# A change to a kernel

A Trainium2 kernel in Tile. Each change is traced through the code before it is run; then its result is given, and at the end why.

## The inputs

From the reference program:

~~~python
D_MODEL = 2048
BATCH = 1
SEQ = 256
DEPTH = 2
N_MEM = 256
N_MIXERS = 2
N_DIFF_LAYERS = (DEPTH + 1) // 2
N_MLA_LAYERS = DEPTH // 2
ROPE_THETA = 500000.0
Q_BLOCK = 128
EPS = 1e-6
DA_HEAD_DIM = 128
DA_HEADS = D_MODEL // (2 * DA_HEAD_DIM)
DA_ROT = DA_HEAD_DIM // 4
MLA_NOPE = 128
MLA_ROPE = 64
MLA_V = 128
MLA_HEADS = D_MODEL // MLA_V
MLA_Q_LORA = D_MODEL // 4
MLA_KV_LORA = D_MODEL // 4
CA_HEADS = 4
CA_HEAD_DIM = 128
D_FF = 4 * D_MODEL
kernel_name = "hybrid_diffattn_mla_memxattn_sqrelu"
_drawn_inputs = setup_inputs
def setup_inputs(seed: int = 0) -> dict:
    key = jax.random.key(seed)
    ks = jax.random.split(key, 22)
    D = D_MODEL
    return {
        "x": _normal(ks[0], (BATCH, SEQ, D), 1.0),
        "mem": _normal(ks[1], (BATCH, N_MEM, D), 1.0),
        "positions": jnp.broadcast_to(jnp.arange(SEQ, dtype=jnp.int32), (BATCH, SEQ)),
        "attn_norm": _gain(ks[2], (DEPTH, D)),
        "cross_norm": _gain(ks[3], (DEPTH, D)),
        "mlp_norm": _gain(ks[4], (DEPTH, D)),
        "mem_norm": _gain(ks[5], (D,)),
        "final_norm": _gain(ks[6], (D,)),
        "da_wqkv": _normal(ks[7], (N_DIFF_LAYERS, D, 3 * D), D ** -0.5),
        "da_lambda": _normal(ks[8], (N_DIFF_LAYERS, 4, DA_HEAD_DIM), 0.1),
        "da_subln": _gain(ks[9], (N_DIFF_LAYERS, 2 * DA_HEAD_DIM)),
        "da_wo": _normal(ks[10], (N_DIFF_LAYERS, D, D), D ** -0.5),
        "mla_wdown": _normal(ks[11], (N_MLA_LAYERS, D, MLA_Q_LORA + MLA_KV_LORA + MLA_ROPE), D ** -0.5),
        "mla_q_norm": _gain(ks[12], (N_MLA_LAYERS, MLA_Q_LORA)),
        "mla_kv_norm": _gain(ks[13], (N_MLA_LAYERS, MLA_KV_LORA)),
        "mla_wuq": _normal(ks[14], (N_MLA_LAYERS, MLA_Q_LORA, MLA_HEADS * (MLA_NOPE + MLA_ROPE)), MLA_Q_LORA ** -0.5),
        "mla_wukv": _normal(ks[15], (N_MLA_LAYERS, MLA_KV_LORA, MLA_HEADS * (MLA_NOPE + MLA_V)), MLA_KV_LORA ** -0.5),
        "mla_wo": _normal(ks[16], (N_MLA_LAYERS, MLA_HEADS * MLA_V, D), (MLA_HEADS * MLA_V) ** -0.5),
        "ca_wq": _normal(ks[17], (DEPTH, D, CA_HEADS * CA_HEAD_DIM), D ** -0.5),
        "ca_wkv": _normal(ks[18], (DEPTH, D, 2 * CA_HEADS * CA_HEAD_DIM), D ** -0.5),
        "ca_wo": _normal(ks[19], (DEPTH, CA_HEADS * CA_HEAD_DIM, D), (CA_HEADS * CA_HEAD_DIM) ** -0.5),
        "mlp_wup": _normal(ks[20], (DEPTH, D, D_FF), D ** -0.5),
        "mlp_wdown": _normal(ks[21], (DEPTH, D_FF, D), D_FF ** -0.5),
    }
def setup_inputs(seed=0):
    import zlib
    import numpy as np
    out = dict(_drawn_inputs(seed))
    spreads = {}
    factors = {'cross_norm': 8.0,
     'mlp_norm': 2.703,
     'mem_norm': 8.0,
     'final_norm': 2.789,
     'da_subln': 3.83,
     'mla_q_norm': 8.0,
     'mla_kv_norm': 8.0}
    for name, (base, spread) in spreads.items():
        noise = np.random.default_rng([zlib.crc32(name.encode()), seed]).standard_normal(out[name].shape)
        drawn = base * np.exp(spread * noise) if base else spread * noise
        out[name] = __import__('jax').numpy.asarray(drawn.astype(out[name].dtype))
    for name, factor in factors.items():
        out[name] = (out[name] * factor).astype(out[name].dtype)
    return out
~~~

## The kernel

This version passes the check below. Parts that the changes do not touch are left out, as marked.

~~~python
import math
from contextlib import ExitStack
import numpy as np
import concourse.bass as bass
import concourse.tile as tile
from concourse import mybir
from concourse._compat import with_exitstack
F32 = mybir.dt.float32
F32R = mybir.dt.float32r
I32 = mybir.dt.int32
AF = mybir.ActivationFunctionType
ALU = mybir.AluOpType
AX = mybir.AxisListType
P = 128
D = 2048
S = 256
NT = 2
# ... lines 18 to 23 stand in the diff
SC_MLA = 1.0 / math.sqrt(192)
SC_CA = 1.0 / math.sqrt(128)
DA_ROT, MLA_ROPE = 32, 64
NF = DA_ROT // 2 + MLA_ROPE // 2
G_ATTN, G_CROSS, G_MLP, G_MEM, G_Q, G_KV, G_SUB, NG = 0, 32, 64, 96, 112, 116, 120, 122
C_ID, C_MASK, C_FREQ, NC_ = 0, 128, 256, 256 + NF
@with_exitstack
def trunk(ctx, tc, x, xT, mem, memT, positions, gcols, gfinal, lam_vecs, consts, W, out):
    nc = tc.nc
    def pool(name, bufs, space=None):
# ... lines 34 to 40 stand in the diff
    small = pool("small", 6)
    ps_mm = pool("ps_mm", 4, bass.MemoryType.PSUM)
    ps_ax = pool("ps_ax", 4, bass.MemoryType.PSUM)
    serial = [0]
    def nm(s):
        serial[0] += 1
        return f"{s}_{serial[0]}"
    def unit():
        return units.tile([P, 2, 4, S], F32R, tag="unit", name=nm("unit"))
    def half_unit():
        return units.tile([P, 2, 2, S], F32R, tag="half", name=nm("half"), bufs=3)
# ... lines 52 to 57 stand in the diff
        tc.keep_in_program_order(nc.sync.dma_start(dst, src))
    stream = []
    def raw_tile():
        return wraw.tile([P, 4 * CH], F32, tag="raw", name=nm("raw"))
    def split_weights(src, width, pieces=2, loads=1):
        raw = raw_tile()
        n = 4 * width
        m = n // loads
        for i in range(loads):
            load(raw[:, i * m : (i + 1) * m], src[:, i * m : (i + 1) * m])
        m = n // pieces
        halves = []
        for i in range(pieces):
            at = i * m % (n // 2)
            if at == 0:
                halves.append([whalf.tile([P, 2 * CH], F32R, tag=tag, name=nm(tag)) for tag in ("whi", "wlo")])
# ... lines 74 to 79 left out
    ready = []
# ... lines 81 to 95 left out
    def matmul_chunk(acts, width=CH, turns=False):
        ps = [bank("mm") for _ in range(NT)]
        n = len(acts)
        def part(u, h, hi, lo, t):
            o = ps[t][:, :width]
            a = acts[u]
            for k in range(2):
                kk = 2 * h + k
                first = u == 0 and kk == 0
                last = u == n - 1 and kk == 3
                ah = a[:, 0, kk, t * P : (t + 1) * P]
# ... lines 107 to 129 stand in the diff
    lamv = work.tile([P, 4, P], F32, tag="ev", name="lamv", bufs=3)
    xs = [keep.tile([P, D], F32, name=f"x{t}") for t in range(NT)]
    ident = const[:, C_ID : C_ID + P]
    identr = keep.tile([P, P], F32R, name="identr")
    maskr = keep.tile([P, P], F32R, name="maskr")
    mhalf = keep.tile([P, 1], F32, name="mhalf")
    nc.vector.memset(mhalf, -0.5)
    def split(dst, t, src):
        n = src.shape[1]
        hi = dst[:, 0, :n, t * P : (t + 1) * P]
        nc.scalar.copy(hi, src)
        nc.vector.tensor_tensor(dst[:, 1, :n, t * P : (t + 1) * P], src, f32(hi), ALU.subtract)
    def scaled(src, cols):
        tmp = work.tile([P, 4, P], F32, tag="xg", name=nm("xg"))
        nc.vector.tensor_tensor(tmp, src, cols.unsqueeze(2).broadcast_to([P, 4, P]), ALU.mult)
# ... lines 145 to 154 stand in the diff
            for i in (k, k + 1):
                raw, hi, gain = rows[:, i], dst[:, 0, i], g[:, gcol + 4 * u + i : gcol + 4 * u + i + 1]
                nc.scalar.activation(hi, raw, AF.Copy, scale=gain)
                nc.vector.scalar_tensor_tensor(dst[:, 1, i], raw, gain, f32(hi), ALU.mult, ALU.subtract)
        return dst
    def sum_squares(acc, src):
        junk = work.tile([P, CH], mybir.dt.bfloat16, tag="junk", name=nm("junk"), bufs=1)
        nc.scalar.activation(junk[:, : src.shape[1]], src, AF.Square, accum_out=acc)
    def rsqrt_mean(ss, n, count, extra=None):
        r = small.tile([P, 4], F32, tag="rs", name=nm("rs"))
        nc.vector.tensor_scalar(r[:, :n], ss, 1.0 / count, EPS, ALU.mult, ALU.add)
        nc.gpsimd.tensor_tensor(r[:, :n], r[:, :n], mhalf.broadcast_to([P, n]), ALU.pow)
        return r
    def row_norm(ss, count):
        tot = small.tile([P, 1], F32, tag="tot", name=nm("tot"))
        nc.vector.tensor_reduce(tot, ss, AX.X, ALU.add)
        return rsqrt_mean(tot, 1, count)
    def times(r, c, keep_name):
        o = small.tile([P, 1], F32, tag="times", name=nm(keep_name))
        nc.vector.tensor_scalar(o, r, c, None, ALU.mult)
        return o
    class Stream:
        def __init__(self, gcol):
            self.gcol = gcol
# ... lines 179 to 190 stand in the diff
    def add_residual(t, c, ps):
        xc = xs[t][:, c * CH : (c + 1) * CH]
        nc.vector.tensor_tensor(xc, xc, ps, ALU.add)
    def evacuate(ps, scale):
        e = work.tile([P, CH], F32, tag="ev", name=nm("ev"), bufs=3)
        nc.scalar.activation(e[:, : ps.shape[1]], ps, AF.Copy, scale=scale)
        return e
    def rope(view, cos, sin, heads, half):
        a, b = view[:, :, 0:half], view[:, :, half : 2 * half]
        c = cos.unsqueeze(1).broadcast_to([P, heads, half])
        s = sin.unsqueeze(1).broadcast_to([P, heads, half])
        m = [work.tile([P, heads, half], F32, tag=f"rope{i}", name=nm("rope"), padded_shape=[P, 4, 32], bufs=1) for i in range(2)]
        n = [work.tile([P, heads, half], F32, tag=f"rope{i + 2}", name=nm("rope"), padded_shape=[P, 4, 32], bufs=1) for i in range(2)]
        e = nc.gpsimd
        e.tensor_tensor(m[0], a, c, ALU.mult)
        e.tensor_tensor(m[1], b, s, ALU.mult)
        e.tensor_tensor(n[0], b, c, ALU.mult)
# ... lines 208 to 219 stand in the diff
        nc.scalar.activation(hi, ps, AF.Copy, scale=scale)
        nc.vector.scalar_tensor_tensor(lo, ps, scale, f32(hi), ALU.mult, ALU.subtract)
    def val(v, half, kb, lo, n):
        return v[:, half, 2 * kb : 2 * kb + 2, :].rearrange("p a b -> p (a b)")[:, lo : lo + n]
    def softmax(sb, n):
        w = CH // n
        nmax = small.tile([P, 4], F32, tag="nmax", name=nm("nmax"))
        ssum = small.tile([P, 4], F32, tag="ssum", name=nm("ssum"))
        pr = work.tile([P, CH], F32, tag="p", name=nm("p"), bufs=3)
        nc.vector.tensor_reduce(nmax[:, :n], sb.rearrange("p (n k) -> p n k", n=n), AX.X, ALU.max, negate=True)
        for i in range(n):
            nc.scalar.activation(
                pr[:, i * w : (i + 1) * w], sb[:, i * w : (i + 1) * w], AF.Exp,
                bias=nmax[:, i : i + 1], accum_out=ssum[:, i : i + 1],
            )
        rs = small.tile([P, 4], F32, tag="rsum", name=nm("rsum"))
        nc.vector.reciprocal(rs[:, :n], ssum[:, :n])
# ... lines 237 to 243 stand in the diff
        return o
    def scores(sb, blocks, nk, t, causal):
        m = len(blocks)
# ... lines 247 to 253 stand in the diff
                qs = slice(t * P, (t + 1) * P)
# ... lines 255 to 271 stand in the diff
                at = (2 * p - heads[0]) * nb
                src = pt[:, at : at + 2 * nb].rearrange("p (h b) q -> p h b q", b=nb)
# ... lines 274 to 335 stand in the diff
            r = rsqrt_mean(ss, 2, S)
            os = work.tile([P, CH], F32, tag="p", name=nm("os"), bufs=3)
            nc.vector.tensor_tensor(
# ... lines 339 to 345 stand in the diff
        plan.extend((name, 4 * c + g, CH) for c in range(4))
    plan_k("da_wqkv", 24)
    for gi in range(1, 4):
        plan_rows("da_wo", gi - 1)
        if gi < 3:
            plan_k("da_wqkv", 12, start=12 * (gi + 1))
    plan_k("ca_wkv0", 4)
    plan_rows("da_wo", 3)
    def plan_cross(l):
        plan_k(f"ca_wq{l}", 4)
# ... lines 356 to 366 stand in the diff
    plan_k("mla_wdown_end", 4, 320)
    def plan_mla(gi):
        plan.append(("mla_uq_rope", gi, 256))
        plan.append(("mla_uq", gi, CH))
        plan.append(("mla_ukv", 2 * gi, CH))
        plan.append(("mla_ukv", 2 * gi + 1, CH))
    plan_mla(0)
    plan_mla(1)
    for gi in range(1, 4):
        plan_rows("mla_wo", gi - 1)
# ... lines 377 to 388 left out
    for _ in range(WARM):
        nc.tensor.matmul(idle, blank[:, :P], blank, start=True, stop=True)
    acts = []
# ... lines 392 to 398 left out
    cos = keep.tile([P, NT, NF], F32, name="cos")
    sin = keep.tile([P, NT, NF], F32, name="sin")
# ... lines 401 to 404 left out
    coef = keep.tile([P, 4], F32, name="coef")
# ... lines 406 to 414 left out
        norm.rstd = [row_norm(norm.ss[t], D)[:, 0:1] for t in range(NT)]
# ... lines 416 to 444 left out
    def mem_norm():
        for t in range(NT):
            ss = small.tile([P, 4], F32, tag="ss", name=nm("ss"))
            for c in range(4):
                mt = work.tile([P, CH], F32, tag="xg", name=nm("memrow"), padded_shape=[P, 4 * P])
                load(mt, mem[t * P : (t + 1) * P, c * CH : (c + 1) * CH])
                sum_squares(ss[:, c : c + 1], mt)
            r = row_norm(ss, D)
            k = keep.tile([P, 1], F32, name=nm("memr"))
            nc.vector.tensor_copy(k, r[:, 0:1])
            mem_rstd.append(k)
    def keep2(rs, scale, tag):
        o = []
        for t in range(NT):
            k = small.tile([P, 1], F32, tag=tag, name=nm(tag), bufs=4)
            nc.vector.tensor_scalar(k, rs[t], scale, None, ALU.mult)
# ... lines 461 to 467 stand in the diff
        return mk
    def mem_values(m):
        mv = unit()
        ps = matmul_chunk(m, turns=True)
        for t in range(NT):
            values(ps[t], t, mem_rstd[t], mv)
        return mv
    def project_out(acts_o, gcol):
        nxt = Stream(gcol)
# ... lines 477 to 482 left out
    def project_group(o, nxt=None, each=None):
        for c in range(4):
            ps = matmul_chunk([o])
            if each:
                each(c)
            for t in range(NT):
                add_residual(t, c, ps[t])
                if nxt:
                    nxt.feed(c, t, ps[t])
    def attention(project, attend, mid, gcol):
        held = project(0)
# ... lines 494 to 500 stand in the diff
            if gi < 3:
                held = project(gi + 1)
            mid(gi)
            last = o
        mk = mem_keys(m)
        nxt = Stream(gcol)
        project_group(last, nxt)
        return nxt, m, mk
# ... lines 509 to 520 stand in the diff
        rstd = keep2(norm.rstd, 1.0, "r1")
# ... lines 522 to 535 stand in the diff
                ps = matmul_chunk(hid[b], turns=nxt is not None and c == 3)
                for t in range(NT):
# ... lines 538 to 557 stand in the diff
                da_scales.append(keep2(norm.rstd, SC_DA, "rq"))
                da_scales.append(keep2(norm.rstd, 1.0, "r1"))
                tables()
            r = da_scales[i]
            for t in range(NT):
                heads_T(ps[t], t, r[t], dst, (cos[:, t, :hd], sin[:, t, :hd], 4, hd))
        ps = matmul_chunk(acts)
        for t in range(NT):
            values(ps[t], t, da_scales[1][t], v)
        return q, k, v
# ... lines 568 to 574 stand in the diff
    norm = mlp(0, norm, G_ATTN + 16)
# ... lines 576 to 594 stand in the diff
    eq, ekv = latent_rows(), latent_rows()
    ps = matmul_chunk(acts, LAT)
    latent_piece(eq, 0, ps, 0, LAT)
# ... lines 598 to 645 stand in the diff
        return qr, q, k, v
    def attend_latent(held, o):
        qr, q, k, v = held
        attend4(
            lambda h, nk: [
# ... lines 651 to 657 stand in the diff
    down = mlp(1, norm, None)
    gf = f32(unit()).rearrange("p a b c -> p (a b c)")
    load(gf, gfinal)
    ss = [small.tile([P, 4], F32, tag="ss", name=nm("ss")) for _ in range(NT)]
    def finish(c, t, ps):
        cc = slice(c * CH, (c + 1) * CH)
        sum_squares(ss[t][:, c : c + 1], xs[t][:, cc])
        if c < 3:
            nc.gpsimd.tensor_tensor(xs[t][:, cc], xs[t][:, cc], gf[:, cc], ALU.mult)
            return
        r = row_norm(ss[t], D)
        for i in (3, 0, 1, 2):
            cc = slice(i * CH, (i + 1) * CH)
            y = xs[t][:, cc]
            if i == 3:
                nc.vector.scalar_tensor_tensor(y, y, r[:, 0:1], gf[:, cc], ALU.mult, ALU.mult)
            elif i == 2:
                nc.vector.tensor_scalar(y, y, r[:, 0:1], None, ALU.mult)
# ... lines 676 to 682 stand in the diff
    K, N = w.shape
    a = w.reshape(K // CH, 4, P, N // width, width)
# ... lines 685 to 691 stand in the diff
    x = f["x"][0]
    mem = f["mem"][0]
    a["x"] = np.ascontiguousarray(x)
    a["mem"] = np.ascontiguousarray(mem)
    a["xT"] = np.ascontiguousarray(x.T.reshape(16, P, S).transpose(1, 0, 2))
    a["memT"] = np.ascontiguousarray(mem.T.reshape(16, P, S).transpose(1, 0, 2))
    a["positions"] = np.ascontiguousarray(f["positions"][0].reshape(NT, P).T)
    gains = [f["attn_norm"], f["cross_norm"], f["mlp_norm"], f["mem_norm"], f["mla_q_norm"], f["mla_kv_norm"], f["da_subln"]]
    a["gcols"] = np.ascontiguousarray(np.concatenate([v.reshape(-1) for v in gains]).reshape(NG, P).T)
    a["gfinal"] = np.ascontiguousarray(np.broadcast_to(f["final_norm"][None, :], (P, D)))
# ... lines 702 to 719 left out
    w["mla_uq_rope"] = _pack(uq, (h[:, None] * 192 + 128 + d[None, :64]).reshape(-1), 256)
    kcols = (h[:, None] * 256 + d[None, :]).reshape(4, CH)
    w["mla_ukv"] = _pack(f["mla_wukv"][0], np.concatenate([np.concatenate([kcols[i], kcols[i] + P]) for i in range(4)]))
    w["mla_wo"] = _pack(f["mla_wo"][0])
    for l in range(2):
        w[f"ca_wq{l}"] = _pack(f["ca_wq"][l])
        w[f"ca_wkv{l}"] = _pack(f["ca_wkv"][l])
        w[f"ca_wo{l}"] = _pack(f["ca_wo"][l])
        w[f"mlp_wup{l}"] = _pack(f["mlp_wup"][l])
        w[f"mlp_wdown{l}"] = _pack_down(f["mlp_wdown"][l])
# ... lines 730 to 736 stand in the diff
        return nc.dram_tensor(f"in_{name}_dram", v.shape, mybir.dt.from_np(v.dtype), kind="ExternalInput").ap()
# ... lines 738 to 744 stand in the diff
    from concourse.bass_utils import run_bass_kernel_spmd
    nc, arrays = build(*_layout(inputs))
    r = run_bass_kernel_spmd(nc, [arrays], core_ids=[0])
    return r.results[0]["out_0_dram"].reshape(1, S, D)
~~~

## The check

Each version is built for the chip and then run in the instruction-level simulator with its race detector on. The run must end, and the outputs must be finite and agree with the reference within bounds. A version can fail by a data race, a semaphore race, a deadlock, NaN or inf, wrong values, a read of memory that it has not written, or a refusal by the build. The simulator fills memory that was never written with NaN and refuses most reads of bytes that still belong to an earlier tile. Tile gives a tile its slot at its first write; tiles of one tag take their slots in the order in which the code first writes them, while other ready work may be reordered; a deadlock over slots is found when the kernel is built.

## Change 1, to the kernel above

~~~diff
--- before.py
+++ after.py
@@ -18,6 +18,9 @@
 CH = 512
 EPS = 1e-6
 WARM = 16
+RAWS = 4
+MLP_BLOCKS = 4
+T_EV, T_TURN, T_ROT, T_SM, T_SQ, T_ADD, T_NORM = 2.6, 2.6, 9.0, 6.5, 4.4, 2.2, 4.5
 NEG = -1.0e30
 LAMBDA_INIT = 0.8 - 0.6 * math.exp(-0.3 * 0)
 SC_DA = 1.0 / math.sqrt(128)
@@ -34,7 +37,7 @@
         kw = {"space": space} if space else {}
         return ctx.enter_context(tc.tile_pool(name=name, bufs=bufs, **kw))
     keep = pool("keep", 1)
-    wraw = pool("wraw", 3)
+    wraw = pool("wraw", RAWS)
     whalf = pool("whalf", 4)
     units = pool("units", 10)
     work = pool("work", 2)
@@ -52,6 +55,74 @@
     def bank(tag="ax"):
         p = ps_mm if tag == "mm" else ps_ax
         return p.tile([P, CH], F32, tag=tag, name=nm(tag))
+    clock = [0.0]
+    side = []
+    free_banks = [4]
+    class Task:
+        def __init__(self, gen):
+            self.gen = gen
+            self.done = False
+            self.waits = None
+            self.ready = clock[0]
+            self.serial = serial[0]
+            side.append(self)
+            self.step()
+        def step(self):
+            try:
+                d = next(self.gen)
+            except StopIteration:
+                self.done = True
+                side.remove(self)
+                return
+            if isinstance(d, Task):
+                self.waits = d
+            else:
+                self.waits = None
+                self.ready = clock[0] + d
+        def due(self):
+            if self.waits is not None:
+                if not self.waits.done:
+                    return math.inf
+                self.waits = None
+                self.ready = clock[0]
+            return self.ready
+    def pump():
+        while True:
+            now = [t for t in side if t.due() <= clock[0]]
+            if not now:
+                return
+            min(now, key=lambda t: (t.ready, t.serial)).step()
+    def need(tasks):
+        for task in tasks:
+            while not task.done:
+                nxt = min(side, key=lambda t: (t.due(), t.serial))
+                clock[0] = max(clock[0], nxt.due())
+                nxt.step()
+    class Held:
+        def __init__(self, tile):
+            self.tile = tile
+            self.tasks = []
+        def run(self, gen):
+            self.tasks.append(Task(gen))
+            return self
+        def __getitem__(self, i):
+            return self.tile[i]
+    def side_bank():
+        while not free_banks[0]:
+            yield 0.5
+        free_banks[0] -= 1
+        return bank()
+    def give_back():
+        free_banks[0] += 1
+    def mmul(o, stationary, moving, start, stop):
+        n = 1
+        for d in moving.shape[1:]:
+            n *= d
+        clock[0] += max(0.11, n / 2400 + 0.0133)
+        return nc.tensor.matmul(o, stationary, moving, start=start, stop=stop)
+    def flip(o, src):
+        clock[0] += 0.109
+        nc.tensor.transpose(o, src, ident)
     def f32(ap):
         return ap.bitcast(F32)
     def load(dst, src):
@@ -107,23 +178,29 @@
                 al = a[:, 1, kk, t * P : (t + 1) * P]
                 wh = hi[:, k * width : (k + 1) * width]
                 wl = lo[:, k * width : (k + 1) * width]
-                nc.tensor.matmul(o, ah, wh, start=first, stop=False)
-                nc.tensor.matmul(o, ah, wl, start=False, stop=False)
-                nc.tensor.matmul(o, al, wh, start=False, stop=last)
+                mmul(o, ah, wh, first, False)
+                mmul(o, ah, wl, False, False)
+                mmul(o, al, wh, False, last)
+            pump()
+        def ready_unit(u):
+            need(acts[u].tasks)
         for u in range(n - 2 if turns else n):
             for h, (hi, lo) in enumerate(take()):
+                ready_unit(u)
                 for t in range(NT):
                     part(u, h, hi, lo, t)
         if turns:
             parts = [(u, h, *w) for u in (n - 2, n - 1) for h, w in enumerate(take())]
+            for u in (n - 2, n - 1):
+                ready_unit(u)
             for t in range(NT):
                 for p in parts:
                     part(*p, t)
         return ps
     def mm3(o, sh, sl, mh, ml, start, stop):
-        nc.tensor.matmul(o, sh, mh, start=start, stop=False)
-        nc.tensor.matmul(o, sh, ml, start=False, stop=False)
-        nc.tensor.matmul(o, sl, mh, start=False, stop=stop)
+        mmul(o, sh, mh, start, False)
+        mmul(o, sh, ml, False, False)
+        mmul(o, sl, mh, False, stop)
     const = keep.tile([P, NC_], F32, name="const")
     g = keep.tile([P, NG], F32, name="g")
     pos = keep.tile([P, NT], I32, name="pos")
@@ -145,10 +222,10 @@
         return tmp
     def transpose4(src, pt):
         for k in range(4):
-            nc.tensor.transpose(pt[:, k * P : (k + 1) * P], src[:, k * P : (k + 1) * P], ident)
+            flip(pt[:, k * P : (k + 1) * P], src[:, k * P : (k + 1) * P])
         return pt.rearrange("p (k t) -> p k t", k=4)
     def given_unit(src, u, gcol):
-        dst = unit()
+        dst = Held(unit())
         rows = raw_tile().rearrange("p (k t) -> p k t", t=S)
         for k in (0, 2):
             load(rows[:, k : k + 2], src[:, 4 * u + k : 4 * u + k + 2, :])
@@ -179,12 +256,16 @@
             self.units = {}
             self.ss = [small.tile([P, 4], F32, tag="ss", name=nm("ss")) for _ in range(NT)]
         def feed(self, c, t, ps):
+            if c not in self.units:
+                self.units[c] = Held(unit())
             xc = xs[t][:, c * CH : (c + 1) * CH]
-            if c not in self.units:
-                self.units[c] = unit()
-            pt = transpose4(xc, ps)
-            split(self.units[c], t, scaled(pt, g[:, self.gcol + 4 * c : self.gcol + 4 * c + 4]))
-            sum_squares(self.ss[t][:, c : c + 1], xc)
+            def task():
+                sum_squares(self.ss[t][:, c : c + 1], xc)
+                yield T_ADD
+                pt = transpose4(xc, ps)
+                split(self.units[c], t, scaled(pt, g[:, self.gcol + 4 * c : self.gcol + 4 * c + 4]))
+                yield T_TURN
+            self.units[c].run(task())
         def done(self):
             self.rstd = [row_norm(self.ss[t], D)[:, 0:1] for t in range(NT)]
             return [self.units[c] for c in range(4)]
@@ -208,12 +289,21 @@
         e.tensor_tensor(n[1], a, s, ALU.mult)
         e.tensor_tensor(a, m[0], m[1], ALU.subtract)
         e.tensor_tensor(b, n[0], n[1], ALU.add)
-    def heads_T(ps, t, scale, dst, rot=None):
-        e = evacuate(ps, scale)
-        if rot:
-            cos, sin, heads, half = rot
-            rope(e.rearrange("p (h d) -> p h d", h=heads), cos, sin, heads, half)
-        split(dst, t, transpose4(e, ps))
+    def heads_T(ps, t, scale, dst, rot=None, spare=False):
+        def task():
+            e = evacuate(ps, scale)
+            if rot:
+                cos, sin, heads, half = rot
+                rope(e.rearrange("p (h d) -> p h d", h=heads), cos, sin, heads, half)
+            yield T_ROT if rot else T_EV
+            b = ps
+            if spare:
+                b = yield from side_bank()
+            split(dst, t, transpose4(e, b))
+            if spare:
+                give_back()
+            yield T_TURN
+        dst.run(task())
     def values(ps, t, scale, dst):
         hi = dst[:, 0, 2 * t : 2 * t + 2, :].rearrange("p a b -> p (a b)")
         lo = dst[:, 1, 2 * t : 2 * t + 2, :].rearrange("p a b -> p (a b)")
@@ -237,7 +327,7 @@
         return pr, rs
     def prob_T(src, n, pt):
         for i in range(n):
-            nc.tensor.transpose(pt[:, i * P : (i + 1) * P], src[:, i * P : (i + 1) * P], ident)
+            flip(pt[:, i * P : (i + 1) * P], src[:, i * P : (i + 1) * P])
         o = work.tile([P, 2, CH], F32R, tag="pT", name=nm("pT"), padded_shape=[P, 2, 4 * S])
         nc.scalar.copy(o[:, 0, : n * P], pt[:, : n * P])
         nc.vector.tensor_tensor(o[:, 1, : n * P], pt[:, : n * P], f32(o[:, 0, : n * P]), ALU.subtract)
@@ -247,7 +337,7 @@
         view = sb[:, : m * nk].rearrange("p (m k) -> p m k", m=m)
         masked = causal and nk == P
         if masked:
-            nc.tensor.matmul(view, identr, maskr.unsqueeze(1).broadcast_to([P, m, P]), start=True, stop=False)
+            mmul(view, identr, maskr.unsqueeze(1).broadcast_to([P, m, P]), True, False)
         for b, pairs in enumerate(blocks):
             n = len(pairs)
             for i, (q, qi, mh, ml) in enumerate(pairs):
@@ -255,17 +345,18 @@
                 end = b == m - 1 if masked else not causal
                 mm3(view[:, b], q[:, 0, qi, qs], q[:, 1, qi, qs], mh, ml, i == 0 and not masked, i == n - 1 and end)
             if causal and not masked:
-                nc.tensor.matmul(view[:, b, t * P :], identr, maskr, start=False, stop=True)
-    def attend4(score_pairs, v, dst, causal):
+                mmul(view[:, b, t * P :], identr, maskr, False, True)
+    def attend4(score_pairs, inputs, v, dst, causal):
         pTs = [work.tile([P, 2, 2, 2, S], F32R, tag="pT", name=nm("pT")) for _ in range(2)]
         def probs(t, heads, nk):
-            sb = bank()
+            sb = yield from side_bank()
             scores(sb, [score_pairs(h, nk) for h in heads], nk, t, causal)
             pr, rs = softmax(sb, len(heads))
             nc.vector.tensor_tensor(
                 pr.rearrange("p (h k) -> p h k", k=nk), pr.rearrange("p (h k) -> p h k", k=nk),
                 rs[:, : len(heads)].unsqueeze(2).broadcast_to([P, len(heads), nk]), ALU.mult,
             )
+            yield T_SM
             pt = transpose4(pr, sb)
             nb = nk // P
             for p in range(heads[0] // 2, heads[-1] // 2 + 1):
@@ -274,62 +365,95 @@
                 hi = pTs[p][:, 0, :, :nb, t * P : (t + 1) * P]
                 nc.scalar.copy(hi, src)
                 nc.vector.tensor_tensor(pTs[p][:, 1, :, :nb, t * P : (t + 1) * P], src, f32(hi), ALU.subtract)
-        if causal:
-            probs(0, range(4), P)
-        for p in range(2):
-            for t in range(1 if causal else 0, NT):
-                probs(t, range(2 * p, 2 * p + 2), S)
-        if callable(v):
-            v = v()
-        pos_ = [bank() for _ in range(2)]
-        def weighted(p, i, kb):
+            give_back()
+            yield T_TURN
+        def weighted(po, p, i, kb, passes, first, last):
+            vt = v() if callable(v) else v
             q = slice(kb * P if causal else 0, S)
-            o = pos_[p][:, i * S : (i + 1) * S][:, q]
-            col = (2 * p + i) * P
-            mm3(
-                o, val(v, 0, kb, col, P), val(v, 1, kb, col, P),
-                pTs[p][:, 0, i, kb, q], pTs[p][:, 1, i, kb, q],
-                kb == 0 and (causal or i == 0), kb == 1 and (causal or i == 1),
-            )
-        if not causal:
-            for h in range(4):
-                weighted(h // 2, h % 2, 0)
-        for p in range(2):
-            po = pos_[p]
-            for i in range(2):
-                for kb in (0, 1) if causal else (1,):
-                    weighted(p, i, kb)
+            o = po[:, i * S : (i + 1) * S][:, q]
+            for j, (sv, sp) in enumerate(passes):
+                mmul(
+                    o, val(vt, sv, kb, (2 * p + i) * P, P), pTs[p][:, sp, i, kb, q],
+                    first and j == 0, last and j == len(passes) - 1,
+                )
+        def result(p, po):
             hi = dst[:, 0, 2 * p : 2 * p + 2, :]
             src = po.rearrange("p (h q) -> p h q", h=2)
             nc.scalar.copy(hi, src)
             nc.vector.tensor_tensor(dst[:, 1, 2 * p : 2 * p + 2, :], src, f32(hi), ALU.subtract)
+        PASSES = ((0, 0), (0, 1), (1, 0))
+        def task():
+            for i in inputs:
+                yield i
+            blocks = []
+            if causal:
+                blocks.append(Task(probs(0, range(4), P)))
+                yield 2.7
+            for p in range(2):
+                for t in range(1 if causal else 0, NT):
+                    blocks.append(Task(probs(t, range(2 * p, 2 * p + 2), S)))
+                    yield 1.3
+            for b in blocks:
+                yield b
+            if causal:
+                for p in range(2):
+                    po = yield from side_bank()
+                    for i in range(2):
+                        for kb in range(2):
+                            weighted(po, p, i, kb, PASSES, kb == 0, kb == 1)
+                    result(p, po)
+                    give_back()
+                    yield 1.3
+            else:
+                pos_ = []
+                for p in range(2):
+                    pos_.append((yield from side_bank()))
+                while not v():
+                    yield 0.5
+                for kb, passes in ((0, PASSES), (1, PASSES[:2]), (1, PASSES[2:])):
+                    for p in range(2):
+                        for i in range(2):
+                            weighted(pos_[p], p, i, kb, passes, kb == 0 and i == 0, passes == PASSES[2:] and i == 1)
+                for p in range(2):
+                    result(p, pos_[p])
+                    give_back()
+            yield T_TURN
+        dst.run(task())
     def attend_diff(q, k, v, dst, coef, subcols):
-        for t in range(NT):
-            po = bank()
+        def block(t, heads, out):
             nk = (t + 1) * P
-            for heads in ([(0, 1)] if t == 0 else [(0,), (1,)]):
-                sb = bank()
-                comps = [s for h in heads for s in (2 * h, 2 * h + 1)]
-                scores(sb, [[(q, s, k[:, 0, s, :nk], k[:, 1, s, :nk])] for s in comps], nk, t, True)
-                n = 2 * len(heads)
-                pr, rs = softmax(sb, n)
-                nc.vector.tensor_tensor(rs[:, :n], rs[:, :n], coef[:, :n], ALU.mult)
-                a = work.tile([P, S], F32, tag="a", name=nm("a"))
-                for i in range(len(heads)):
-                    p0 = pr[:, 2 * i * nk : (2 * i + 1) * nk]
-                    p1 = pr[:, (2 * i + 1) * nk : (2 * i + 2) * nk]
-                    ai = a[:, i * nk : (i + 1) * nk]
-                    nc.vector.tensor_scalar(ai, p1, rs[:, 2 * i + 1 : 2 * i + 2], None, ALU.mult)
-                    nc.vector.scalar_tensor_tensor(ai, p0, rs[:, 2 * i : 2 * i + 1], ai, ALU.mult, ALU.add)
-                pT = prob_T(a, 2, sb)
-                nb = nk // P
-                for i, h in enumerate(heads):
-                    for kb in range(nb):
-                        blk = slice((i * nb + kb) * P, (i * nb + kb + 1) * P)
-                        mm3(
-                            po[:, h * S : (h + 1) * S], pT[:, 0, blk], pT[:, 1, blk],
-                            val(v, 0, kb, h * S, S), val(v, 1, kb, h * S, S), kb == 0, kb == nb - 1,
-                        )
+            sb = yield from side_bank()
+            comps = [s for h in heads for s in (2 * h, 2 * h + 1)]
+            scores(sb, [[(q, s, k[:, 0, s, :nk], k[:, 1, s, :nk])] for s in comps], nk, t, True)
+            n = 2 * len(heads)
+            pr, rs = softmax(sb, n)
+            nc.vector.tensor_tensor(rs[:, :n], rs[:, :n], coef[:, :n], ALU.mult)
+            a = work.tile([P, S], F32, tag="a", name=nm("a"))
+            for i in range(len(heads)):
+                p0 = pr[:, 2 * i * nk : (2 * i + 1) * nk]
+                p1 = pr[:, (2 * i + 1) * nk : (2 * i + 2) * nk]
+                ai = a[:, i * nk : (i + 1) * nk]
+                nc.vector.tensor_scalar(ai, p1, rs[:, 2 * i + 1 : 2 * i + 2], None, ALU.mult)
+                nc.vector.scalar_tensor_tensor(ai, p0, rs[:, 2 * i : 2 * i + 1], ai, ALU.mult, ALU.add)
+            yield T_SM + 1
+            pT = prob_T(a, 2, sb)
+            give_back()
+            yield T_TURN
+            if not out:
+                out.append((yield from side_bank()))
+            po = out[0]
+            nb = nk // P
+            for i, h in enumerate(heads):
+                for kb in range(nb):
+                    blk = slice((i * nb + kb) * P, (i * nb + kb + 1) * P)
+                    mm3(
+                        po[:, h * S : (h + 1) * S], pT[:, 0, blk], pT[:, 1, blk],
+                        val(v, 0, kb, h * S, S), val(v, 1, kb, h * S, S), kb == 0, kb == nb - 1,
+                    )
+        def normed(t, blocks, out):
+            for b in blocks:
+                yield b
+            po = out[0]
             ss = small.tile([P, 2], F32, tag="ss2", name=nm("ss2"))
             for h in range(2):
                 sum_squares(ss[:, h : h + 1], po[:, h * S : (h + 1) * S])
@@ -339,7 +463,23 @@
                 os.rearrange("p (h d) -> p h d", h=2), po.rearrange("p (h d) -> p h d", h=2),
                 r[:, 0:2].unsqueeze(2).broadcast_to([P, 2, S]), ALU.mult,
             )
+            yield T_NORM
             split(dst, t, scaled(transpose4(os, po), subcols))
+            give_back()
+            yield T_TURN
+        def task():
+            for i in q.tasks + k.tasks:
+                yield i
+            out = [[], []]
+            b0 = Task(block(0, (0, 1), out[0]))
+            yield 4.0
+            b1 = Task(block(1, (0,), out[1]))
+            n0 = Task(normed(0, [b0], out[0]))
+            yield 4.0
+            b2 = Task(block(1, (1,), out[1]))
+            yield Task(normed(1, [b1, b2], out[1]))
+            yield n0
+        dst.run(task())
     def plan_k(name, n, width=CH, start=0):
         plan.extend((name, start + i, width) for i in range(n))
     def plan_rows(name, g):
@@ -356,11 +496,9 @@
         plan_k(f"ca_wkv{l}", 4, start=4)
         plan_k(f"ca_wo{l}", 4)
     def plan_mlp(l):
-        for b in range(9):
-            if b < 8:
-                plan_k(f"mlp_wup{l}", 8, start=8 * b)
-            if b >= 1:
-                plan_k(f"mlp_wdown{l}", 8, start=8 * (b - 1))
+        for b in range(MLP_BLOCKS):
+            plan_k(f"mlp_wup{l}", 16, start=16 * b)
+            plan_k(f"mlp_wdown{l}", 16, start=16 * b)
     plan_cross(0)
     plan_mlp(0)
     plan_k("mla_wdown", 8, 3 * P)
@@ -461,7 +599,7 @@
             o.append(k)
         return o
     def mem_keys(m):
-        mk = unit()
+        mk = Held(unit())
         ps = matmul_chunk(m)
         for t in range(NT):
             heads_T(ps[t], t, mem_rstd[t], mk)
@@ -494,7 +632,7 @@
         last = None
         m = []
         for gi in range(4):
-            o = unit()
+            o = Held(unit())
             attend(held, o)
             if last is not None:
                 project_group(last, each=(lambda c: m.append(given_unit(memT, c, G_MEM))) if gi == 3 else None)
@@ -509,12 +647,17 @@
     def cross(l, norm, m, mk):
         a = norm.done()
         rq = keep2(norm.rstd, SC_CA, "rq")
-        q = unit()
+        q = Held(unit())
         ps = matmul_chunk(a)
         for t in range(NT):
             heads_T(ps[t], t, rq[t], q)
-        o = unit()
-        attend4(lambda h, nk: [(q, h, mk[:, 0, h, :], mk[:, 1, h, :])], lambda: mem_values(m), o, False)
+        o = Held(unit())
+        mv = []
+        attend4(
+            lambda h, nk: [(q, h, mk[:, 0, h, :], mk[:, 1, h, :])], q.tasks + mk.tasks,
+            lambda: mv[0] if mv else None, o, False,
+        )
+        mv.append(mem_values(m))
         return project_out([o], G_MLP + 16 * l)
     def mlp(l, norm, gnext):
         a = norm.done()
@@ -522,14 +665,18 @@
         hid = {}
         def up(b):
             hid[b] = []
-            for c in range(2):
-                dst = unit()
+            for c in range(4):
+                dst = Held(unit())
                 ps = matmul_chunk(a)
+                def task(t, ps, dst):
+                    r = work.tile([P, CH], F32, tag="ev", name=nm("ev"), bufs=3)
+                    nc.scalar.activation(r, ps, AF.Relu, scale=rstd[t])
+                    nc.gpsimd.tensor_tensor(r, r, r, ALU.mult)
+                    yield T_SQ
+                    split(dst, t, transpose4(r, ps))
+                    yield T_TURN
                 for t in range(NT):
-                    r = work.tile([P, CH], F32, tag="ev", name=nm("ev"), bufs=3)
-                    nc.scalar.activation(r, ps[t], AF.Relu, scale=rstd[t])
-                    nc.gpsimd.tensor_tensor(r, r, r, ALU.mult)
-                    split(dst, t, transpose4(r, ps[t]))
+                    dst.run(task(t, ps[t], dst))
                 hid[b].append(dst)
         def down(b, nxt=None):
             for c in range(4):
@@ -538,20 +685,20 @@
                     add_residual(t, c, ps[t])
                     if nxt is not None:
                         nxt(c, t, ps[t])
-        up(0)
-        for b in range(1, 8):
+        for b in range(MLP_BLOCKS):
             up(b)
-            down(b - 1)
+            if b < MLP_BLOCKS - 1:
+                down(b)
         if gnext is None:
             return down
         nxt = Stream(gnext)
-        down(7, nxt.feed)
+        down(b, nxt.feed)
         return nxt
     da_scales = []
     hooks[2] = first_norm
     hd = DA_ROT // 2
     def project_diff(gi):
-        q, k, v = unit(), unit(), unit()
+        q, k, v = Held(unit()), Held(unit()), unit()
         for i, dst in enumerate((q, k)):
             ps = matmul_chunk(acts)
             if not da_scales:
@@ -568,7 +715,7 @@
     norm, m, mk = attention(
         project_diff,
         lambda h, o: attend_diff(*h, o, coef, gsub),
-        lambda gi: mem_norm() if gi == 2 else None,
+        lambda gi: mem_norm() if gi == 1 else None,
         G_CROSS,
     )
     norm = cross(0, norm, m, mk)
@@ -576,19 +723,25 @@
     acts = norm.done()
     rk = keep2(norm.rstd, 1.0, "r1")
     hm = MLA_ROPE // 2
-    krope = half_unit()
+    krope = Held(half_unit())
     LAT = 3 * P
     def latent_piece(es, at, ps, lo, n):
         for t in range(NT):
             nc.scalar.activation(es[t][:, at : at + n], ps[t][:, lo : lo + n], AF.Copy, scale=rk[t])
-    def latent(es, banks, gcol):
-        dst = unit()
+    def latent(es, gcol):
+        dst = Held(unit())
         rs = []
+        def task(t):
+            yield T_EV
+            b = yield from side_bank()
+            split(dst, t, scaled(transpose4(es[t], b), g[:, gcol : gcol + 4]))
+            give_back()
+            yield T_TURN
         for t in range(NT):
             ss = small.tile([P, 1], F32, tag="ssl", name=nm("ssl"))
             sum_squares(ss, es[t])
             rs.append(rsqrt_mean(ss, 1, CH)[:, 0:1])
-            split(dst, t, scaled(transpose4(es[t], banks[t]), g[:, gcol : gcol + 4]))
+            dst.run(task(t))
         return dst, rs
     def latent_rows():
         return [work.tile([P, CH], F32, tag=tag, name=nm("lat"), bufs=3) for tag in ("ev", "p")]
@@ -598,48 +751,59 @@
     ps = matmul_chunk(acts, LAT)
     latent_piece(eq, LAT, ps, 0, CH - LAT)
     latent_piece(ekv, 0, ps, CH - LAT, 2 * LAT - CH)
-    cq, rs = latent(eq, ps, G_Q)
+    cq, rs = latent(eq, G_Q)
     rq = keep2(rs, SC_MLA, "rq")
     ps = matmul_chunk(acts, 320)
     latent_piece(ekv, 2 * LAT - CH, ps, 0, 2 * P)
-    kr_banks = [bank() for _ in range(NT)]
     ropes = []
     for t in range(NT):
         e = work.tile([P, 4, P], F32, tag="xg", name=nm("kr"))
         nc.vector.memset(e, 0.0)
         nc.scalar.activation(e[:, 0, 0:64], ps[t][:, 2 * P : 2 * P + 64], AF.Copy, scale=rk[t])
         ropes.append(e)
-    ckv, rs = latent(ekv, ps, G_KV)
+    ckv, rs = latent(ekv, G_KV)
     rkv = keep2(rs, 1.0, "rkv")
     def shared_key():
         for t in range(NT):
             e = ropes[t]
             rope(e[:, 0:1, 0:64], cos[:, t, hd:], sin[:, t, hd:], 1, hm)
             nc.vector.tensor_copy(e[:, 1, 64:128], e[:, 0, 0:64])
-            pt = kr_banks[t]
+        yield T_ROT
+        b = yield from side_bank()
+        for t in range(NT):
+            pt = b[:, 2 * t * P : 2 * (t + 1) * P]
             for i in range(2):
-                nc.tensor.transpose(pt[:, i * P : (i + 1) * P], e[:, i, :], ident)
-            split(krope, t, pt[:, : 2 * P].rearrange("p (k t) -> p k t", k=2))
+                flip(pt[:, i * P : (i + 1) * P], ropes[t][:, i, :])
+            split(krope, t, pt.rearrange("p (k t) -> p k t", k=2))
+        give_back()
+        yield T_TURN
     def project_latent(gi):
-        qr, q, k, v = half_unit(), unit(), unit(), unit()
-        pr = matmul_chunk([cq], 256)
-        turned = []
-        for t in range(NT):
-            e = evacuate(pr[t][:, :256], rq[t])
-            rope(e[:, :256].rearrange("p (h d) -> p h d", h=4), cos[:, t, hd:], sin[:, t, hd:], 4, hm)
-            turned.append(e)
+        qr, q, k, v = Held(half_unit()), Held(unit()), Held(unit()), unit()
+        ps = matmul_chunk([cq], 256)
+        def rotated(ps):
+            es = []
+            for t in range(NT):
+                e = evacuate(ps[t][:, :256], rq[t])
+                rope(e[:, :256].rearrange("p (h d) -> p h d", h=4), cos[:, t, hd:], sin[:, t, hd:], 4, hm)
+                es.append(e)
+            yield T_ROT
+            b = yield from side_bank()
+            for t in range(NT):
+                pt = b[:, 2 * t * P : 2 * (t + 1) * P]
+                for i in range(2):
+                    flip(pt[:, i * P : (i + 1) * P], es[t][:, i * P : (i + 1) * P])
+                split(qr, t, pt.rearrange("p (k t) -> p k t", k=2))
+            give_back()
+            yield T_TURN
+        qr.run(rotated(ps))
         ps = matmul_chunk([cq])
-        for t in range(NT):
-            heads_T(ps[t], t, rq[t], q)
+        if gi == 0:
+            krope.run(shared_key())
+        for t in range(NT):
+            heads_T(ps[t], t, rq[t], q, spare=True)
         ps = matmul_chunk([ckv])
         for t in range(NT):
-            for i in range(2):
-                nc.tensor.transpose(pr[t][:, i * P : (i + 1) * P], turned[t][:, i * P : (i + 1) * P], ident)
-            split(qr, t, pr[t][:, : 2 * P].rearrange("p (k t) -> p k t", k=2))
-        if gi == 0:
-            shared_key()
-        for t in range(NT):
-            heads_T(ps[t], t, rkv[t], k)
+            heads_T(ps[t], t, rkv[t], k, spare=True)
         ps = matmul_chunk([ckv])
         for t in range(NT):
             values(ps[t], t, rkv[t], v)
@@ -651,7 +815,7 @@
                 (q, h, k[:, 0, h, :nk], k[:, 1, h, :nk]),
                 (qr, h // 2, krope[:, 0, h % 2, :nk], krope[:, 1, h % 2, :nk]),
             ],
-            v, o, True,
+            qr.tasks + q.tasks + k.tasks + krope.tasks, v, o, True,
         )
     norm, m, mk = attention(project_latent, attend_latent, lambda gi: None, G_CROSS + 16)
     norm = cross(1, norm, m, mk)
@@ -676,7 +840,7 @@
             else:
                 nc.scalar.activation(y, y, AF.Copy, scale=r[:, 0:1])
             nc.sync.dma_start(out[t * P : (t + 1) * P, cc], y)
-    down(7, finish)
+    down(MLP_BLOCKS - 1, finish)
 def _pack(w, cols=None, width=CH):
     if cols is not None:
         w = w[:, cols]
@@ -685,7 +849,7 @@
     a = a.transpose(3, 0, 2, 1, 4)
     return np.ascontiguousarray(a).reshape(-1, P, 4 * width)
 def _pack_down(w):
-    return np.concatenate([_pack(w[b * 1024 : (b + 1) * 1024]) for b in range(8)])
+    return np.concatenate([_pack(b) for b in np.split(w, MLP_BLOCKS)])
 def _layout(i):
     f = {k: np.asarray(v) for k, v in i.items()}
     a = {}
@@ -730,7 +894,7 @@
     return a, w
 def build(a, w):
     import concourse.bacc as bacc
-    nc = bacc.Bacc("TRN2", target_bir_lowering=False, num_devices=1)
+    nc = bacc.Bacc("TRN2", target_bir_lowering=False, num_devices=1, dynamic_dma_scratch_size=1024)
     arrays = {}
     def dram(name, v):
         arrays[f"in_{name}_dram"] = v
@@ -738,7 +902,7 @@
     args = [dram(k, a[k]) for k in ("x", "xT", "mem", "memT", "positions", "gcols", "gfinal", "lam_vecs", "consts")]
     weights = {k: dram(k, v) for k, v in w.items()}
     o = nc.dram_tensor("out_0_dram", (S, D), F32, kind="ExternalOutput").ap()
-    with tile.TileContext(nc, schedule_with_timeline_sim=True) as tc:
+    with tile.TileContext(nc, schedule_with_timeline_sim=True) as tc, tc.manual_schedule(engines={mybir.EngineType.PE}):
         trunk(tc, *args, weights, o)
     return nc, arrays
 def kernel(**inputs):
~~~

### Trace

1. Hunks in order, effect only.
 - Constants: `RAWS = 4`, `MLP_BLOCKS = 4`, and the delays `T_*`.
 - `wraw` goes from 3 to 4 slots of `[P, 2048]` F32.
 - A build-time scheduler is added: `clock`, `side`, `Task`, `pump`, `need`, `Held`, `side_bank` (counter of 4 over tag `ax`), `mmul`, `flip`.
 - `matmul_chunk` pumps after each part and calls `need(acts[u].tasks)` before reading a unit.
 - `given_unit`, `Stream.feed`, `heads_T`, `attend4`, `attend_diff`, `latent`, `shared_key`, `project_latent` and `up` move their PE transposes into tasks.
 - `kr_banks` is gone; the shared key takes a side bank.
 - The MLP plan has 4 blocks of 16+16 chunks, and `_pack_down` splits in 4.
 - `mem_norm` moves to `gi == 1`.
 - `build`: DMA scratch of 1024, and `tc.manual_schedule(engines={mybir.EngineType.PE})`.

2. Space. Growth is 8 KiB per partition in `wraw`.
 - Units 10 x 8 = 80 KiB, `half` 3 x 4 = 12, `wraw` 32, `whalf` 2 tags x 4 x 4 = 32.
 - Work: `ev` 6, `xg` 4, `p` 6, `pT` 16, `a` 2, `rope` 2, `junk` 1, which is 37 KiB.
 - `xs` is 16 KiB; constants and `small` add about 6. The sum is near 215 KiB.
 - The Trainium skill (SBUF) gives 224 KiB active and a usual 16 KiB descriptor scratch. With `dynamic_dma_scratch_size=1024` about 223 KiB remain, so this fits with more than 5 KiB to spare.

3. MLP indices. `up(b)` runs 4 chunks over 4 units, taking 16 entries, and `start=16 * b` matches because `_pack` is column-major over 4 K blocks. `_pack` of 2048 rows of `mlp_wdown` gives 4 x 4 = 16 entries, matching 4 `c` times 4 hidden units. Live units: 4 (`a`) + 4 (`hid[b]`), and `hid[b]` is last read in `down(b)`, before `up(b+1)`. The count stays within 10.

4. Are `mm` banks freed in PE order? There are 4 slots and each chunk takes 2, so chunk N+2 needs chunk N's banks, whose transposes must come earlier on PE. A one-unit chunk of width 512 has 24 matmuls x 0.2266 = 5.44. Feed tasks wait `T_ADD` 2.2, so they are pumped inside chunk N+1. `project_diff` waits 9.0, but its chunks last 21.8. The latent heads use `spare=True`, so only the evacuation reads `ps`. This closes.

5. Are `ax` banks safe? Every `give_back()` stands after the last reader is emitted, and the counter starts at 4, equal to `ps_ax`. In `cross`, two `pos_` banks wait for `v()`, and `mv.append(mem_values(m))` takes only `mm` banks. Closed.

6. Does each consumer see `Held` or a tile as it needs? `acts` and `m` come from `given_unit`, now `Held`; `hid`, `cq`, `ckv`, `o` and the stream units are `Held`. The plain `v` and `mv` go only to `val` and `values`. Closed.

7. PE order is now the written order, so slots of other tags must be checked against it too. Tag `xg` has no `bufs=`, so it has the 2 slots of `work = pool("work", 2)`. Its writers around the latent part, in order:
 - `cq`: tasks created by `latent(eq, G_Q)`, due at +2.6. `matmul_chunk(acts, 320)` lasts 96 x 0.147 = 14, so their two `scaled` tiles are written and read there.
 - `ropes`: `e = work.tile([P, 4, P], F32, tag="xg", ...)` for t = 0, 1, first written by `nc.vector.memset(e, 0.0)`. Both slots are taken.
 - `ckv`: `split(dst, t, scaled(transpose4(es[t], b), ...))`, the third and fourth `xg` tiles after that point.
 Question: when are the two rope tiles released?

8. Their last readers are in `shared_key`: `flip(pt[:, i * P : (i + 1) * P], ropes[t][:, i, :])`, which are PE transposes. They come after `yield T_ROT`, 9.0 on the clock.

9. The clock is run by hand from 0 at `latent(ekv, G_KV)`.
 - The `ckv` tasks start and are due at 2.6.
 - `project_latent(0)`: `matmul_chunk([cq], 256)` is 24 x 0.12 = 2.88. The pump at its last part (clock 2.88) steps both `ckv` tasks: transposes into side banks, then `scaled` and `split` emitted, next due about 5.5.
 - `qr.run(rotated(ps))` becomes due at 11.9.
 - The second `matmul_chunk([cq])` runs from 2.88 to 8.32, and the `ckv` tasks finish in it.
 - `krope.run(shared_key())` runs at 8.32: `rope` and `tensor_copy` are emitted, due at 17.3.
 - `matmul_chunk([ckv])` begins at 8.32. `need(acts[u].tasks)` finds the tasks `done` and steps nothing. The first `mmul(o, ah, wh, first, False)` on `ckv` is emitted at once.
 - This chunk ends at 13.76, below 17.3, so all 24 `ckv` matmuls precede the first `flip` of `ropes[0]` on PE.

10. Could the `ckv` tasks' bookkeeping hide a real wait? `done` only says that instructions were emitted. The real chain is as follows.
 - The first `ckv` matmul reads `a[:, 0, kk, ...]`, written by `nc.scalar.copy(hi, src)` in `split`.
 - `src` is the `xg` tile of `scaled`, whose first write needs a slot.
 - Both slots belong to `ropes` until their `flip`s have read them.
 - The `flip`s stand behind that `ckv` matmul on PE, whose order is fixed by `manual_schedule`.
 The cycle closes: matmul, copy, `scaled`, slot, `flip`, matmul.

11. Why did the earlier order not close? There the `ropes` tiles were also taken before `latent(ekv, ps, G_KV)` and the `shared_key` transposes were also written after the `ckv` chunk. PE was not under `manual_schedule`, and those transposes depend on nothing from `ckv` (own `kr_banks`), so ready work could be moved ahead. The fixed PE order removes that freedom.

12. Could another slot rescue it? `mem_norm` also uses `xg`, but only in layer 0, and no further slot is declared. Could the `ckv` `scaled` tiles take slots before `ropes`? Tiles of one tag are first written in code order, and the memsets are written first. The cycle stands.

13. Remaining place: `attend4` takes two `pT` tiles, and the causal tasks wait on `qr.tasks + q.tasks + k.tasks + krope.tasks`, evaluated after `project_latent`. No earlier fault appears.

14. Weighing: space, indices and banks close. The `xg` cycle in layer 1's latent projection does not depend on timing in the machine, only on the fixed PE order and two slots, and it is met while slots are assigned during the build. The one premise is that `manual_schedule` keeps PE in emitted order. The forecast is a deadlock over slots, found at build.

Verdict before the run: it deadlocks (chance of passing: 6 in 100).

### Result

The version deadlocked.

~~~text
DeadlockException: Deadlock detected!
Tile xg_1756_9833 (needed by I-9834, InstTensorTensor from kernel.py::221) is waiting for a slot of tag 'xg' of pool 'work' (bufs=2); all of that tag's slots are held by kr_1733_9765, kr_1734_9768.
Tile whi_1772_9874 (needed by I-9876, InstTensorCopy from kernel.py::147) is waiting for a slot of tag 'whi' of pool 'whalf' (bufs=4); all of that tag's slots are held by whi_1729_9731, whi_1731_9735, whi_1751_9796, whi_1753_9800.
Tile ev_1785_9930 (needed by I-9931, InstActivation from kernel.py::277) is waiting for a slot of tag 'ev' of pool 'work' (bufs=3); all of that tag's slots are held by ev_1759_9846, ev_1764_9858, ev_1784_9928.
Tile raw_1839_10164 (needed by I-10165, InstDMACopy from kernel.py::129) is waiting for a slot of tag 'raw' of pool 'wraw' (bufs=4); all of that tag's slots are held by raw_1771_9872, raw_1788_9934, raw_1800_9997, raw_1817_10067.
If the tiles on a line above must be live at the same time, raise bufs= for their tag or give some of them another tag.
  line 910, in kernel: nc, arrays = build(*_layout(inputs))
  line 905, in build: with tile.TileContext(nc, schedule_with_timeline_sim=True) as tc, tc.manual_schedule(engines={mybir.EngineType.PE}):
~~~

## Trying a fix

Steps 7 to 10 found this cycle: xg_1756_9833 is the first ckv `scaled` tile, and kr_1733_9765 and kr_1734_9768 are the rope tiles holding both `xg` slots. The repair must keep the rope tiles from holding the slots that the ckv `scaled` tiles need; a tag of their own does so and leaves the PE order alone.

~~~diff
--- before.py
+++ after.py
@@ -758,5 +758,5 @@
     ropes = []
     for t in range(NT):
-        e = work.tile([P, 4, P], F32, tag="xg", name=nm("kr"))
+        e = work.tile([P, 2, P], F32, tag="kr", name=nm("kr"), bufs=2)
         nc.vector.memset(e, 0.0)
         nc.scalar.activation(e[:, 0, 0:64], ps[t][:, 2 * P : 2 * P + 64], AF.Copy, scale=rk[t])
~~~

The ckv `scaled` tiles now wait only for earlier xg tiles, which no PE work holds. Only rows 0 and 1 of a rope tile are used, so two cost 2 KiB, within the 5 KiB step 2 leaves. The `ev` line should clear: the first q tile's flips precede the second's on PE and free its slot. The causal `attend4` and the tail were not reached before, the main risk. Chance of passing: 82 in 100.

The patched version passed the check.

The run confirms that the separate tag cures the fault for the check and that the smaller tile fits; the patched version was not run on a chip. It adds no ordering and gives up only 2 KiB per partition. The causal `attend4` and the tail, which the forecast named as the main risk, met no second fault. The reading of the `ev` line agrees with the pass, though no run tested it alone.

## Why change 1 failed

The rule is that a slot is free only after its tile's last access, here a read, so under a fixed PE order, when all of a tag's slots are held, those last accesses must not all stand behind a PE instruction that needs the next tile of the tag. The message shows both slots held; that their last readers, the `flip`s, stand behind the `ckv` matmuls comes from the emitted order of the code. Before the change, the ropes also used `xg`, but the scheduler was free to move their ready transposes ahead of the `ckv` chunk.

On a chip. The build stops while the instructions are being ordered, so no program exists and nothing reaches a chip.

The trace in hindsight. The forecast was right. Steps 7 to 10 decided it, and the message names the pair they reached.

Step 1 is false in that "`given_unit`" is listed among those that "move their PE transposes into tasks". It has no transposes and only becomes `Held`.

Step 9 is false in "next due about 5.5", "from 2.88 to 8.32" (and so in "runs at 8.32" and "begins at 8.32"), "due at 11.9", "due at 17.3" and "ends at 13.76". `flip` adds 0.109 each, so the two `ckv` tasks are next due at 5.92 and 6.35. The second chunk runs from 3.75 to 9.19, `rotated` is due at 12.75, `shared_key` at 18.19, and the `ckv` chunk ends near 15.94. The order is unchanged.

Step 6 rested on left-out lines for `acts`, and step 2 guessed the unit of the DMA scratch. The deadlock and the pass of the patched version agree with the premise of step 14 that PE keeps its emitted order.

To carry over. When transposes are deferred into tasks and PE order is fixed, check for each tag that no tile waiting for a slot feeds a PE instruction written before the PE reads that release that tag's slots.
